# A change to a kernel

A Trainium2 kernel in raw Bass. Each change is traced through the code before it is run; then its result is given, and at the end why.

## The inputs

From the reference program:

~~~python
D_MODEL = 2048
BATCH = 1
SEQ = 256
DEPTH = 2
MIX = D_MODEL
HALF = MIX // 2
HEAD_DIM = 128
N_HEADS = HALF // HEAD_DIM
POOL_WINDOWS = (2, 4, 8, 16)
POOL_GROUPS = len(POOL_WINDOWS)
POOL_GW = HALF // POOL_GROUPS
MOBA_BLOCK = 256
MOBA_TOPK = 3
MOBA_Q_CHUNK = 64
DSA_TOPK_MAX = 256
DSA_IDX_HEADS = 8
DSA_IDX_DIM = 64
DSA_Q_CHUNK = 128
CONV_WIDTH = 31
N_EVEN = (DEPTH + 1) // 2
N_ODD = DEPTH // 2
EVEN_WIDTHS = (HALF, HALF, HALF, HALF, MIX)
EVEN_IN = 4 * HALF + MIX
ODD_WIDTHS = (HALF, HALF, HALF, DSA_IDX_HEADS * DSA_IDX_DIM, DSA_IDX_HEADS, DSA_IDX_DIM, HALF, HALF, MIX)
ODD_IN = 5 * HALF + DSA_IDX_HEADS * DSA_IDX_DIM + DSA_IDX_HEADS + DSA_IDX_DIM + MIX
EPS = 1e-6
NEG_INF = -1e30
kernel_name = 'hybrid_pool_moba_dsa_conformer_trunk'
_drawn_inputs = setup_inputs
def setup_inputs(seed: int = 0) -> dict:
    key = jax.random.key(seed)
    ks = jax.random.split(key, 18)
    f32 = jnp.float32
    def nrm(k, shape, s):
        return jax.random.normal(k, shape, f32) * s
    return {
        'x': nrm(ks[0], (BATCH, SEQ, D_MODEL), 1.0),
        'c': nrm(ks[1], (BATCH, D_MODEL), 1.0),
        'norm_g': 1.0 + nrm(ks[2], (DEPTH, D_MODEL), 0.02),
        'ada_w': nrm(ks[3], (DEPTH, D_MODEL, 3 * D_MODEL), 0.5 * D_MODEL ** -0.5),
        'ada_b': nrm(ks[4], (DEPTH, 3 * D_MODEL), 0.02),
        'w_out': nrm(ks[5], (DEPTH, MIX, D_MODEL), MIX ** -0.5),
        'ev_w_in': nrm(ks[6], (N_EVEN, D_MODEL, EVEN_IN), D_MODEL ** -0.5),
        'pool_w': nrm(ks[7], (N_EVEN, POOL_GROUPS, POOL_GW, POOL_GW), POOL_GW ** -0.5),
        'pool_scale': 1.0 + nrm(ks[8], (N_EVEN, HALF), 0.1),
        'moba_qn': 1.0 + nrm(ks[9], (N_EVEN, HEAD_DIM), 0.02),
        'moba_kn': 1.0 + nrm(ks[10], (N_EVEN, HEAD_DIM), 0.02),
        'od_w_in': nrm(ks[11], (N_ODD, D_MODEL, ODD_IN), D_MODEL ** -0.5),
        'dsa_qn': 1.0 + nrm(ks[12], (N_ODD, HEAD_DIM), 0.02),
        'dsa_kn': 1.0 + nrm(ks[13], (N_ODD, HEAD_DIM), 0.02),
        'conv_w': nrm(ks[14], (N_ODD, CONV_WIDTH, HALF), CONV_WIDTH ** -0.5),
        'conv_b': nrm(ks[15], (N_ODD, HALF), 0.02),
        'conv_ln_g': 1.0 + nrm(ks[16], (N_ODD, HALF), 0.02),
        'conv_ln_b': nrm(ks[17], (N_ODD, HALF), 0.02),
    }
def setup_inputs(seed=0):
    import zlib
    import numpy as np
    out = dict(_drawn_inputs(seed))
    spreads = {}
    factors = {'norm_g': 5.089,
     'ada_b': 2.986,
     'pool_scale': 3.602,
     'moba_qn': 8.0,
     'moba_kn': 8.0,
     'dsa_qn': 8.0,
     'dsa_kn': 8.0,
     'conv_b': 8.0,
     'conv_ln_g': 8.0,
     'conv_ln_b': 8.0}
    for name, (base, spread) in spreads.items():
        noise = np.random.default_rng([zlib.crc32(name.encode()), seed]).standard_normal(out[name].shape)
        drawn = base * np.exp(spread * noise) if base else spread * noise
        out[name] = __import__('jax').numpy.asarray(drawn.astype(out[name].dtype))
    for name, factor in factors.items():
        out[name] = (out[name] * factor).astype(out[name].dtype)
    return out
~~~

## The kernel

This version passes the check below. Parts that the changes do not touch are left out, as marked.

~~~python
from contextlib import ExitStack
import concourse.bass as bass
from concourse import mybir
F32 = mybir.dt.float32
F32R = mybir.dt.float32r
ALU = mybir.AluOpType
ACT = mybir.ActivationFunctionType
AX_X = mybir.AxisListType.X
P = 128
D_MODEL = 2048
SEQ = 256
HALF = D_MODEL // 2
KC = D_MODEL // P
HC = HALF // P
# ... lines 15 to 29 left out
PIECE = 1024
UNITS = D_MODEL // P
GROUP = 4
FIRST = 4 * UNITS
PIECES = [("h", 0, 0), ("h", 0, 1), ("h", 0, 2), ("h", 0, 3), ("h", 1, 0), ("h", 1, 1), ("gate", 0, 0),
# ... lines 35 to 39 left out
WIDE = (12, 8)
# ... lines 41 to 51 left out
def shift_col(layer, j):
    return HC * H_PIECE[layer][j // GROUP] + 4 * (j % GROUP // 2) + 2 + j % 2
def units_at(w):
    first = 4 * UNITS
# ... lines 56 to 71 left out
def build(nc, xT, params, pool_w, w_slabs, ada_units, x1_dram, outT):
    ctx = ExitStack()
    with ctx:
        def sb(name, shape, dt=F32):
            return ctx.enter_context(nc.sbuf_tensor(name, shape, dt))
        def sem(name):
            return ctx.enter_context(nc.semaphore(name))
# ... lines 79 to 82 left out
        acc = sb("acc", [P, 2, PIECE])
# ... lines 84 to 87 left out
        X = sb("X", [P, KC, SEQ])
# ... lines 89 to 99 left out
        ident = sb("ident", [P, P])
        ones = sb("ones", [P, P])
# ... lines 102 to 108 left out
        mod = sb("mod", [P, len(PIECES) * HC])
# ... lines 110 to 113 left out
        ls = sb("ls", [P, 2, QT])
        rl = sb("rl", [P, 2, QT])
        m8 = sb("m8", [P, QT, 8])
        wi = sb("wi", [P, QT, IDX_HEADS])
        lnh = sb("lnh", [P, 2 * HC])
        qgain = sb("qgain", [P, 2])
        ksum = sb("ksum", [P, QT, HC])
        rc = sb("rc", [P, 16])
        psum = [ctx.enter_context(nc.psum_tensor(f"bank{i}", [P, 512], F32)) for i in range(8)]
        Z, S, PT, O, M, XB = psum[0:2], psum[2:4], psum[4], psum[5], psum[6], psum[7]
        squares = SP[:, 0, 0:SEQ]
        VX = V[:].rearrange("p a (b t) -> p (a b) t", t=SEQ)
        KT = X[:, HC:2 * HC, :].rearrange("p a t -> p (a t)").rearrange("p (q n) -> p q n", q=QT)
# ... lines 127 to 133 stand in the diff
        hi_done = sem("hi_done")
        lo_done = sem("lo_done")
        pe_half = sem("pe_half")
        z_free = [sem(f"z_free{i}") for i in range(2)]
        ada_done = sem("ada_done")
        acc_zero = sem("acc_zero")
        mod_sum = sem("mod_sum")
        half_sum = sem("half_sum")
        mod_done = sem("mod_done")
        cexp = sem("cexp")
        const = sem("const")
        pool_self = sem("pool_self")
        dve_seq = sem("dve_seq")
# ... lines 147 to 154 left out
        r_copied = sem("r_copied")
# ... lines 156 to 191 left out
        def unit_slot(n):
            return n % 8 if n < FIRST else n % 4
        def unit_uses(n, t):
            uses = n // 8 + 1 if n < FIRST else FIRST // 8 + (n - FIRST) // 4 + 1
            return uses if t is None else uses + t
        def unit_at(n):
            slot = unit_slot(n)
            if slot < 4:
                return ada[:, slot, :]
            if slot < 6:
                return V[:, slot - 4, :]
            return Y[:, 4 * (slot - 6):4 * (slot - 5), :].rearrange("p a t -> p (a t)")
        def half_slot(w, half):
            return (2 * w + half) % 4
        def half_uses(w, half, t):
            n = (2 * w + half) // 4 + 1
            return n if t is None else n + t
        def x_written(eng, layer, count):
            last = (O0, O1)[layer] + count - 1
            for w in (last - 1, last):
                eng.wait_ge(z_free[w % 2], w // 2 + 2)
        def wide(s):
            return (Z[0], Z[1], S[0], S[1], PT, XB)[s // 2][:, s % 2 * SEQ:(s % 2 + 1) * SEQ]
        def flat(ap):
            return ap.rearrange("p a t -> p (a t)")
        def bank_uses(w, t):
            return w // 2 if t is None else w // 2 + t
        def spare_half(half):
            return Y[:, 4 * half:4 * half + 4, :].rearrange("p a (b n) -> p (a b) n", n=P)
        def load_spare(eng):
            eng.wait_ge(ada_done, FIRST + 4)
            for half in range(2):
                eng.dma_start(spare_half(half), w_slabs[UNSPLIT:UNSPLIT + 1, :, 8 * half:8 * half + 8, :]
                              .rearrange("a p k n -> p (a k) n")).then_inc(y_in[half], 16)
        def load_slab(eng, w, t):
            for half in range(2):
                slot = half_slot(w, half)
                if w == UNSPLIT + 2:
                    eng.wait_ge(pe_half, 2 * (w - 2) + half + 1)
                    eng.sem_inc(raw_in[slot], 16)
                elif w > UNSPLIT:
                    eng.wait_ge(lo_done, 2 * now(w, t) + half + 1)
                    if w == UNSPLIT + 1:
                        eng.wait_ge(pe_half, 2 * w + half + 1)
                elif w >= 2:
                    eng.wait_ge(pe_half, 2 * w + half + 1)
                k0 = K0 if w < V0 else K1
                if k0 <= w < k0 + HC:
                    second = (w - k0) % 2
                    k = 8 * second + 4 * half
                    eng.dma_start(raw[:, slot].rearrange("p (a k) n -> p a (k n)", a=2),
                                  w_slabs[bass.ds(now(w - second, t), 2), :, k:k + 4, :]
                                  .rearrange("a p k n -> p a (k n)")).then_inc(raw_in[slot], 16)
                    continue
                eng.dma_start(raw[:, slot], w_slabs[bass.ds(now(w, t), 1), :, 8 * half:8 * half + 8, :]
                              .rearrange("a p k n -> p (a k) n")).then_inc(raw_in[slot], 16)
        @block.sync
        def _(sp):
            sp.sem_inc(lo_done, 4 + 2 * UNSPLIT)
            sp.sem_inc(ada_done, 4)
            sp.dma_start(par[:], params).then_inc(par_in, 16)
            def load_units(n, count, t):
                for u in range(count):
                    unit = n + u if t is None else n + u + 4 * t
                    if n >= FIRST:
                        sp.wait_ge(ada_done, unit + 1)
                    elif unit >= 8:
# ... lines 259 to 266 stand in the diff
                    sp.wait_ge(ada_done, unit - 3)
                    sp.dma_start(unit_at(unit).rearrange("p (a n) -> p a n", a=2),
# ... lines 269 to 275 stand in the diff
            load_slab(sp, UNSPLIT - 1, None)
            load_spare(sp)
            load_units(*units_at(10), None)
            load_slab(sp, UNSPLIT + 2, None)
            load_slab(sp, UNSPLIT + 1, None)
            load_units(*units_at(11), None)
            load_units(*units_at(12), None)
            def step(w, t):
                load_slab(sp, w + AHEAD, t)
                load_units(*units_at(w), t)
            for w0, w1 in ((13, 14), (14, 22), (22, 34), (34, 48), (48, 62), (62, 72),
                           (72, 91), (91, 99), (99, 110), (110, 125), (125, 131),
# ... lines 288 to 291 left out
                else:
                    run(sp, w0, w1, step)
            for j in range(KC - 4, KC):
                w = O1 + j
                sp.wait_ge(z_free[w % 2], w // 2 + 2)
                sp.dma_start(outT[:, j:j + 1, :], X[:, j:j + 1, :]).then_inc(last_store, 16)
            sp.wait_ge(last_store, 4 * 16)
        @block.gpsimd
        def _(pool):
# ... lines 301 to 305 left out
            pool.memset(acc[:, 0, :], 0.0).then_inc(acc_zero, 1)
            pool.memset(acc[:, 1, :], 0.0).then_inc(acc_zero, 1)
            pool.memset(tab[:], 1.0).then_inc(const, 1)
            pool.memset(ones[:], 1.0).then_inc(const, 1)
            own(pool.memset(ident[:], 0.0))
            pool.affine_select(out=ident[:], in_=ident[:], compare_op=ALU.not_equal, fill=1.0, base=0,
# ... lines 312 to 315 left out
            for c0, c1, q0 in ((0, P, 0), (P, KEYS, P)):
                own(pool.iota(D[:, c0:c1], pattern=[[1, c1 - c0]], base=-q0, channel_multiplier=-1,
                              allow_small_or_imprecise_dtypes=True))
                own(pool.affine_select(out=D[:, c0:c1], in_=D[:, c0:c1], compare_op=ALU.is_ge, fill=-BIG,
                                       base=q0, pattern=[[-1, c1 - c0]], channel_multiplier=1))
            def clear(piece):
                pool.wait_ge(mod_sum, piece - 1)
                pool.memset(acc[:, piece % 2, :], 0.0).then_inc(acc_zero, 1)
# ... lines 324 to 331 left out
            def load_x(layer, m):
                src = xT if layer == 0 else x1_dram
# ... lines 334 to 350 left out
            def store_x(layer, m):
                x_written(pool, layer, 4 * (m + 1))
                pool.dma_start((x1_dram if layer == 0 else outT)[:, 4 * m:4 * m + 4, :],
                               X[:, 4 * m:4 * m + 4, :]).then_inc(store[m], 16)
# ... lines 355 to 358 left out
            pool.dma_start(PW, pool_w).then_inc(pw_in, 16)
# ... lines 360 to 368 left out
            for c0, c1, q0 in ((0, P, 0), (P, KEYS, P)):
                pool.affine_select(out=PTs[:, 0, c0:c1], in_=PTs[:, 0, c0:c1], compare_op=ALU.is_ge,
                                   fill=NEG_INF, base=q0, pattern=[[-1, c1 - c0]],
# ... lines 372 to 399 left out
        def _(act):
# ... lines 401 to 423 left out
            def square_x(i, j):
                if i >= 2:
                    act.wait_ge(stat_done, i - 1)
                act.activation(T[:, i % 2, :], X[:, j, :], ACT.Square).then_inc(sq_done, 1)
            def full_h(chunks):
                for j in chunks:
                    col = shift_col(0, j)
                    act.wait_ge(xr_done, j + 1)
                    act.activation(X[:, j, :], X[:, j, :], ACT.Identity, bias=mod[:, col:col + 1])\
                       .then_inc(h_done, 1)
                    act.wait_ge(h_done, j + 1)
                    act.activation(hhi[:, j, :], X[:, j, :], ACT.Copy).then_inc(hhi_done, 1)
            def upper_h(layer, chunks):
                for j in chunks:
                    col = shift_col(layer, j)
                    act.wait_ge(xr_done, KC * layer + j + 1)
                    act.activation(hhi[:, j, :], X[:, j, :], ACT.Identity, bias=mod[:, col:col + 1])\
# ... lines 441 to 444 left out
            def evict_qk(w, t, q0, kind, layer):
                product(w, t)
                gain = qgain[:, layer:layer + 1] if kind == "q" else 1.0
                act.activation(X[:, bass.ds(now(w, t) - q0, 1), :].rearrange("p a t -> p (a t)"),
                               Z[w % 2][:, 0:SEQ], ACT.Copy, scale=gain)
                act.activation(T[:, w % 2, :], Z[w % 2][:, 0:SEQ], ACT.Square).then_inc(z_free[w % 2], 1)
            def evict_k(w, k0):
                pair = (w - k0) // 2
                if (w - k0) % 2:
                    product(w, None)
                    bank = Z[(k0 + pair) % 2]
                    act.activation(KT[:, :, 2 * P * pair:2 * P * (pair + 1)],
                                   bank[:].rearrange("p (a b) -> p a b", a=QT), ACT.Copy)
# ... lines 458 to 460 left out
                    for n in range(4):
                        q, h = n // 2, 2 * pair + n % 2
                        ins = act.activation(SG[:, q, n % 2 * P:(n % 2 + 1) * P], bank[:, n * P:(n + 1) * P],
# ... lines 464 to 487 left out
            def attend(layer, i):
# ... lines 489 to 499 left out
                if 0 <= i - 1 < HC:
# ... lines 501 to 504 left out
                    act.activation(PTs[:, a % 2, :], PT[:, 0:KEYS], ACT.Copy).then_inc(pt_copied, 1)
                if 0 <= i - 2 < HC:
                    a = HC * layer + i - 2
                    act.wait_ge(pv_done, a + 1)
                    act.activation(X[:, i - 2, :], O[:, 0:SEQ], ACT.Copy).then_inc(o_copied, 1)
                if 0 <= i < HC:
                    a = HC * layer + i
                    act.wait_ge(max_done, a + 1)
                    for q, (c0, c1) in enumerate(((0, P), (P, KEYS))):
                        e = act.activation(SP[:, a % 2, c0:c1], SP[:, a % 2, c0:c1], ACT.Exp,
                                           bias=nm[:, a % 2, q:q + 1], accum_out=ls[:, a % 2, q:q + 1])
                        e.then_inc(exp_done, 1)
            def pool_evict(g):
                act.wait_ge(pool_mm, g + 1)
                for o in range(2):
                    j = 2 * g + o
                    act.activation(Y[:, j, :], PT[:, o * SEQ:(o + 1) * SEQ], ACT.Copy,
                                   scale=par[:, C_PSC + j:C_PSC + j + 1]).then_inc(pool_out, 1)
            def warm(func):
                act.activation(tab[:], tab[:], func)
            act.wait_ge(par_in, 16)
            act.activation(ctmp[:], par[:, C_C:C_C + KC], ACT.Exp, scale=-1.0).then_inc(cexp, 1)
            for l in range(2):
                own(act.activation(qgain[:, l:l + 1], par[:, C_QK + 2 * l:C_QK + 2 * l + 1], ACT.Copy,
                                   scale=float(P) ** -0.5))
            act.activation(lnh[:], par[:, C_LG:C_LG + 2 * HC], ACT.Copy, scale=0.5).then_inc(act_seq, 1)
# ... lines 531 to 545 stand in the diff
                    load_slab(act, w, None)
            full_h(range(12, 14))
            full_h(range(14, 16))
            hi(12, None)
            act.wait_ge(pe_half, 2 * WIDE[0] + 4)
            act.wait_ge(hlo_done, KC)
            for s in range(8):
                read = act.activation(U[:, s, PAD:PAD + SEQ], wide(s), ACT.Copy)
                if s < 4:
                    read.then_inc(z_free[s // 2], 3)
                else:
                    read.then_inc(s_read, 1)
                if s == 1:
                    hi(13, None)
            for i in range(4):
                act.activation(X[:, i, :], wide(8 + i), ACT.Copy, scale=qgain[:, 0:1])
# ... lines 562 to 588 left out
            def square_new(j, t):
# ... lines 590 to 592 left out
                act.activation(T[:, j % 2, :], flat(X[:, bass.ds(now(j, t), 1), :]), ACT.Square)\
# ... lines 594 to 693 left out
                    act.wait_ge(ln_sub, 1)
                    act.activation(U[:, :, 0:SEQ], Y[:], ACT.Square).then_inc(ln_sq, 1)
                if w in (115, 116):
                    normed(range(2 * (w - 115), 2 * (w - 114)))
            for w in (117, 118):
                step_g(w, None, G1, 1)
                normed(range(2 * (w - 115), 2 * (w - 114)))
            run(act, 119, O1, lambda w, t: step_g(w, t, G1, 1))
            round_gated(O1 - 1, None, G1, 1)
            hi(O1 + AHEAD, None)
            run(act, O1 + 1, N_SLABS - AHEAD, lambda w, t: hi(w + AHEAD, t))
        @block.tensor
        def _(pe):
# ... lines 707 to 715 stand in the diff
                for half in range(2):
                    s = half_slot(w, half)
                    pe.wait_ge(lo_done, 2 * now(w, t) + half + 1 + 4)
                    for k in range(8):
                        c = 8 * half + k
                        if gated_last is not None and c >= KC - 2:
                            pe.wait_ge(glo_done, gated_last - KC + c + 1)
                        mm(out, whi[:, s, k, :], ahi[:, c, :], start=(c == 0), stop=False)
                        mm(out, whi[:, s, k, :], alo[:, c, :], start=False, stop=False)
                        last = mm(out, wlo[:, s, k, :], ahi[:, c, :], start=False, stop=(c == KC - 1))
                        if between is not None and c < KC - 1:
                            between(c)
                    last.then_inc(pe_half, 1)
            def slab_both(w, t, gated_last=None, between=None):
                out = Z[w % 2]
                pe.wait_ge(z_free[w % 2], bank_uses(w, t) + 1)
                for half in range(2):
                    s = half_slot(w, half)
                    pe.wait_ge(lo_done, 2 * now(w, t) + half + 1 + 4)
                    for k in range(8):
# ... lines 736 to 738 left out
                        if c:
                            mm(out[:, 0:SEQ], wlo[:, s, k, :], ghi[:, c, :], start=False, stop=False,
                               skip_group_check=True)
                        last = mm(out[:], whi[:, s, k, :], flat(both_g[:, c]), start=(c == 0), stop=(c == KC - 1),
                                  skip_group_check=True)
                        if c == 0:
                            mm(out[:, 0:SEQ], wlo[:, s, k, :], ghi[:, c, :], start=False, stop=False,
# ... lines 746 to 749 left out
            def wide_chunk(layer, w0, c):
                count = WIDE[layer]
                pe.wait_ge(hhi_done, KC * layer + c + 1)
                for s in range(count):
                    half, k = (count * c + s) // 8, (count * c + s) % 8
# ... lines 755 to 757 left out
                    mm(wide(s), whi[:, slot, k, :], hhi[:, c, :], start=(c == 0 and s % 2 == 0), stop=False,
                       skip_group_check=True)
                    mm(wide(s), wlo[:, slot, k, :], hhi[:, c, :], start=False, stop=False, skip_group_check=True)
                pe.wait_ge(hlo_done, KC * layer + c + 1)
                for s in range(count):
                    half, k = (count * c + s) // 8, (count * c + s) % 8
                    last = mm(wide(s), whi[:, half_slot(w0, half), k, :], hlo[:, c, :], start=False,
# ... lines 765 to 767 left out
            def unsplit_chunk(c):
                pe.wait_ge(h_done, c + 1)
                for s in range(WIDE[0]):
# ... lines 771 to 774 left out
                    last = mm(wide(s), raw[:, slot, k, :], X[:, c, :], start=(c == 0 and s % 2 == 0), stop=(c == KC - 1),
# ... lines 776 to 782 left out
            def by_token(bank, chunk, first, last):
                for q in range(QT):
                    ins = mm(bank[:, q:q + 1], chunk[:, q * P:(q + 1) * P], ones[:, 0:1],
                             start=(first and q == 0), stop=last, skip_group_check=True)
                return ins
            def x_stat(i, runtime=None):
                pe.wait_ge(sq_done, (i if runtime is None else runtime) + 1)
                by_token(M, T[:, i % 2, :], i % KC == 0, i % KC == KC - 1).then_inc(stat_done, 1)
            def spread_token(i):
                pe.wait_ge(diag_ready, i + 1)
                for q in range(QT):
                    ins = mm(XB[:, q * P:(q + 1) * P], ones[:], KD[:, q, :], start=True, stop=True)
                ins.then_inc(spread, 1)
            def reduce_part(p, j, half=False):
                if j == 0 and not half:
                    pe.wait_ge(ada_done, UNITS * (p + 1) + 4)
                    if p >= 1:
                        pe.wait_ge(mod_done, p)
                    if p >= 6:
                        pe.wait_ge(o_copied, HC if p < 10 else 2 * HC)
                ins = mm(O[:, j:j + 1], acc[:, p % 2, j * P:(j + 1) * P], ones[:, 0:1], start=True, stop=True)
                if j == HC - 1:
                    ins.then_inc(mod_sum, 1)
                return ins
            def reduce_piece(p):
                for j in range(HC):
                    reduce_part(p, j)
            def with_piece(p):
                return lambda c: c < HC and reduce_part(p, c)
            def qk_stats(w, t, q0):
                pe.wait_ge(z_free[w % 2], bank_uses(w, t) + 2)
                for q in range(QT):
                    ins = mm(M[:, bass.ds(q * KC + now(w, t) - q0, 1)], T[:, w % 2, q * P:(q + 1) * P],
                             ones[:, 0:1], start=True, stop=True)
                ins.then_inc(qk_stat, 1)
            def pool_product(g):
                if g == 0:
                    pe.wait_ge(pw_in, 16)
# ... lines 821 to 823 left out
                for o in range(2):
                    for k in range(2):
                        ins = mm(PT[:, o * SEQ:(o + 1) * SEQ], PW[:, g, k, o * P:(o + 1) * P],
                                 Y[:, 2 * g + k, :], start=(k == 0), stop=(k == 1))
                ins.then_inc(pool_mm, 1)
            def slab_v(w, v0, keys=False):
                pair, second = (w - v0) // 2, (w - v0) % 2
                b = (v0 + pair) % 2
                bank = Z[b]
                if not second:
                    pe.wait_ge(z_free[b], (v0 + 1 - b) // 2 + 1 + 2 * (pair // 2))
                for half in range(2):
                    s = half_slot(w, half)
                    pe.wait_ge(lo_done, 2 * w + half + 1 + 4)
                    for k in range(4):
# ... lines 839 to 843 left out
                        for q in range(QT):
                            out, tokens = bank[:, q * SEQ:(q + 1) * SEQ], slice(q * P, (q + 1) * P)
                            if keys:
                                out = out.rearrange("p (a n) -> p a n", a=2)
                            mm(out, hhi[:, c, tokens], upper, start=(c == 0 and q == 0), stop=False,
                               skip_group_check=True)
                            mm(out, hlo[:, c, tokens], upper, start=False, stop=False, skip_group_check=True)
                            last = mm(out, hhi[:, c, tokens], lower, start=False, stop=(c == KC - 1),
                                      skip_group_check=True)
                    last.then_inc(pe_half, 1)
            def attend(layer, v0, w):
                i = w - v0 - 3
                if 0 <= i + 1 < HC:
# ... lines 857 to 860 left out
                    for q in range(QT):
                        ins = nc.tensor.transpose(M[:, q * P:(q + 1) * P], KD[:, q, :], ident[:])
                    ins.then_inc(kb_done, 1)
                if 0 <= i < HC:
# ... lines 865 to 871 left out
                    mm(S[a % 2][:, 0:P], X[:, i, 0:P], keys[:, 0, :], start=True, stop=True)
                    mm(S[a % 2][:, P:KEYS].rearrange("p (a n) -> p a n", a=2), X[:, i, P:SEQ], keys,
                       start=True, stop=True)\
                        .then_inc(scored, 1)
                if 0 <= i - 1 < HC:
# ... lines 877 to 882 left out
                    for keys in range(0, KEYS, P):
                        ins = nc.tensor.transpose(PT[:, keys:keys + P], SP[:, a % 2, keys:keys + P], ident[:])
                    ins.then_inc(pt_done, 1)
                if 0 <= i - 2 < HC:
# ... lines 887 to 893 left out
                    mm(O[:, 0:SEQ], V[:, 0, h * P:(h + 1) * P], PTs[:, a % 2, 0:SEQ], start=True, stop=False)
                    mm(O[:, P:SEQ], V[:, 1, h * P:(h + 1) * P], PTs[:, a % 2, SEQ:KEYS],
                       start=False, stop=True).then_inc(pv_done, 1)
            def logits(hh):
                c, p0 = hh // 2, IDX_DIM * (hh % 2)
                keys = KW if p0 == 0 else KI
                if hh == 0:
                    pe.wait_ge(z_free[KW1 % 2], KW1 // 2 + 2)
                    pe.wait_ge(s_read, 8)
                if hh == 1:
                    pe.wait_ge(ki_in, 16)
                if hh >= 2:
                    pe.wait_ge(relu, hh - 1)
                mm(S[hh % 2][:, 0:P], QI[p0:p0 + IDX_DIM, c, 0:P], keys[p0:p0 + IDX_DIM, 0:P],
                   start=True, stop=True)
# ... lines 909 to 920 stand in the diff
                if not half:
                    ins.then_inc(half_sum, 1)
# ... lines 923 to 932 stand in the diff
                    reduce_half(p, 1)
                unsplit_chunk(c)
            unsplit_chunk(12)
            unsplit_chunk(13)
# ... lines 937 to 943 stand in the diff
                def step(w, t):
                    slab_h(w, t)
                    qk_stats(w - 1, t, q0)
                return step
            slab_h(12, None)
            for i in range(4):
                pe.wait_ge(q_read, i + 1)
                for q in range(QT):
                    ins = mm(M[:, q * KC + i:q * KC + i + 1], (T, SG)[i // 2][:, i % 2, q * P:(q + 1) * P],
                             ones[:, 0:1], start=True, stop=True)
                ins.then_inc(qk_stat, 1)
            slab_h(13, None)
# ... lines 956 to 959 left out
            for w in range(K0, V0):
# ... lines 961 to 965 left out
                if w == 20:
                    reduce_piece(4)
            for w in range(V0, G0 + 5):
                if w == V0 + 4:
                    reduce_piece(5)
# ... lines 971 to 986 left out
            by_token(M, squares, True, False)
# ... lines 988 to 993 left out
            keep_warm(4)
            spread_token(1)
            keep_warm(6)
            pe.wait_ge(s_added, HC)
            for c in range(KC):
                if c == 2 * GROUP:
                    reduce_piece(9)
# ... lines 1001 to 1005 left out
            for q in range(QT):
                ins = nc.tensor.transpose(XB[:, q * P:(q + 1) * P], KW[:, q * P:(q + 1) * P], ident[:])
# ... lines 1008 to 1016 left out
            for w in range(V1, 117):
# ... lines 1018 to 1027 left out
                if w == 110:
                    pe.wait_ge(conv_seq, N_TAPS)
                    for j in range(HC):
                        ins = mm(XB[:, 0:SEQ], ones[:], Y[:, j, :], start=(j == 0), stop=(j == HC - 1))
                    ins.then_inc(mean_mm, 1)
                if w == 114:
                    spread_token(2)
# ... lines 1035 to 1042 left out
        def _(dve):
# ... lines 1044 to 1056 left out
            def add_units(first, count, t):
                for u in range(count):
                    unit = first + u if t is None else first + u + 4 * t
                    p = first // UNITS
                    k = unit - UNITS * p
                    dve.wait_ge(ada_in[unit_slot(first + u)], 16 * unit_uses(first + u, t))
                    dve.wait_ge(ada_done, unit + 4)
                    dve.scalar_tensor_tensor(acc[:, p % 2, :], unit_at(first + u), cact[:, bass.ds(k, 1)],
                                             acc[:, p % 2, :], ALU.mult, ALU.add).then_inc(ada_done, 1)
            def units(w, t):
                first, count = units_at(w)
                if count:
                    if t is None and first % UNITS == 0:
                        dve.wait_ge(acc_zero, first // UNITS + 1)
                    add_units(first, count, t)
            def half_units(first, count):
                for unit in range(first, first + count):
                    u, p, half = unit % UNITS, unit // UNITS, PIECE // 2
                    out = acc[:, p % 2, PIECE // 2 * (u // 8):PIECE // 2 * (u // 8 + 1)]
                    k = 2 * (u % 8)
                    dve.wait_ge(ada_in[unit_slot(unit)], 16 * unit_uses(unit, None))
                    dve.wait_ge(ada_done, unit + 4)
                    seq(dve.scalar_tensor_tensor(out, unit_at(unit)[:, 0:half], cact[:, k:k + 1], out,
                                                 ALU.mult, ALU.add))
                    settle()
                    dve.scalar_tensor_tensor(out, unit_at(unit)[:, half:], cact[:, k + 1:k + 2], out,
                                             ALU.mult, ALU.add).then_inc(ada_done, 1)
            def keep_cols(p, c0, c1):
                return dve.tensor_tensor(mod[:, p * HC + c0:p * HC + c1], O[:, c0:c1],
                                         par[:, C_ADAB + p * HC + c0:C_ADAB + p * HC + c1], ALU.add)
            def keep_piece(p, first=0):
                dve.wait_ge(mod_sum, p + 1)
                keep_cols(p, first, HC).then_inc(mod_done, 1)
            def gain_cols(layer, g, h0, h1):
                p, j = H_PIECE[layer][g], GROUP * g + 2 * h0
                col = C_NORM + KC * layer + j
                scales = mod[:, p * HC + 4 * h0:p * HC + 4 * h1].rearrange("p (h c) -> p h c", c=4)[:, :, 0:2]
                out, gain = (a.rearrange("p (h c) -> p h c", c=2) for a in (
                    hgain[:, j:j + 2 * (h1 - h0)], par[:, col:col + 2 * (h1 - h0)]))
                return dve.scalar_tensor_tensor(out, scales, 1.0, gain, ALU.add, ALU.mult)
            def make_gain(layer, g, h0=0):
                dve.wait_ge(mod_done, H_PIECE[layer][g] + 1)
                gain_cols(layer, g, h0, 2).then_inc(gain_ready, 1)
            def rsqrt(i, cols, src, count, keys=None):
                a, s, r, y = (st[:, k, 0:cols] for k in (0, 1, 2, 3))
                if keys is not None:
                    parts = a.rearrange("p (q n) -> p q n", q=QT)
                    seq(dve.tensor_scalar(parts[:, :, HC:KC], keys, 1.0 / count, EPS, ALU.mult, ALU.add))
                    a, src = parts[:, :, 0:HC], src.rearrange("p (q n) -> p q n", q=QT)[:, :, 0:HC]
                    settle()
                dve.tensor_scalar(a, src, 1.0 / count, EPS, ALU.mult, ALU.add).then_inc(var_ready, 1)
                a = st[:, 0, 0:cols]
                dve.wait_ge(root_done, i + 1)
                seq(dve.reciprocal(r, s))
                settle()
                seq(dve.tensor_tensor(y, r, r, ALU.mult))
                settle()
                seq(dve.scalar_tensor_tensor(st[:, 4, 0:cols], y, -0.5, a, ALU.mult, ALU.mult))
                settle()
                seq(dve.scalar_tensor_tensor(rr[:, 0:cols], st[:, 4, 0:cols], 1.5, r, ALU.add, ALU.mult))
                settle()
            def token_diag():
                for q in range(QT):
# ... lines 1120 to 1126 stand in the diff
                factors = (DS[:, 0, 0:SEQ], XB[:, 0:SEQ])[layer]
                dve.scalar_tensor_tensor(X[:, j, :], X[:, j, :], hgain[:, j:j + 1], factors,
                                         ALU.mult, ALU.mult).then_inc(xr_done, 1)
            def lower_h(layer, j):
                col = shift_col(layer, j)
                dve.wait_ge(xr_done, KC * layer + j + 1)
                dve.wait_ge(hhi_done, KC * layer + j + 1)
                if layer == 0:
                    dve.tensor_tensor(hlo[:, j, :], X[:, j, :], hhi[:, j, :].bitcast(F32), ALU.subtract)\
                       .then_inc(hlo_done, 1)
                    return
                dve.scalar_tensor_tensor(hlo[:, j, :], X[:, j, :], mod[:, col:col + 1],
                                         hhi[:, j, :].bitcast(F32), ALU.add, ALU.subtract).then_inc(hlo_done, 1)
            def make_h(layer, chunks, lead=2):
                for i in range(len(chunks) + lead):
                    if i < len(chunks):
                        norm_x(layer, chunks[i])
                    if i >= lead:
                        lower_h(layer, chunks[i - lead])
            def gate(w, t, g0, layer):
                i = KC * layer + now(w, t) - g0
                half, j = (w - g0) // HC, now(w, t) - g0 - HC * ((w - g0) // HC)
                src = (Y, X)[half] if layer == 0 else (X, Y)[half]
# ... lines 1150 to 1153 left out
                if src is X and t is None:
# ... lines 1155 to 1164 left out
            def add_x(w, t, o0, layer):
# ... lines 1166 to 1171 left out
                out, factor = flat(X[:, bass.ds(j, 1), :]), mod[:, bass.ds(gcol + j, 1)]
# ... lines 1173 to 1205 left out
            def attend(layer, i):
                if 0 <= i + 1 < HC:
                    a = HC * layer + i + 1
                    dve.wait_ge(kb_done, a + 1)
                    dve.tensor_scalar(KT[:, :, (i + 1) * P:(i + 2) * P],
                                      M[:, 0:SEQ].rearrange("p (q n) -> p q n", q=QT),
                                      par[:, C_QK + 2 * layer + 1:C_QK + 2 * layer + 2], None,
                                      ALU.mult).then_inc(kmul, 1)
                if 0 <= i < HC:
# ... lines 1215 to 1219 left out
                    for q, (c0, c1) in enumerate(((0, P), (P, KEYS))):
                        ins = dve.scalar_tensor_tensor(SP[:, a % 2, c0:c1], S[a % 2][:, c0:c1],
                                                       rr[:, KC * q + i:KC * q + i + 1], DS[:, a % 2, c0:c1],
# ... lines 1223 to 1227 left out
                if 0 <= i < HC:
                    settle()
                    dve.wait_ge(s_added, a0(layer, i) + 1)
                    for q, (c0, c1) in enumerate(((0, P), (P, KEYS))):
                        ins = dve.tensor_reduce(nm[:, i % 2, q:q + 1], SP[:, i % 2, c0:c1], AX_X, ALU.max,
# ... lines 1233 to 1239 left out
            def divide(layer, i):
                if 0 <= i < HC:
# ... lines 1242 to 1245 left out
                    for q, (c0, c1) in enumerate(((0, P), (P, KEYS))):
                        ins = dve.tensor_scalar(SP[:, i % 2, c0:c1], SP[:, i % 2, c0:c1], rl[:, i % 2, q:q + 1],
# ... lines 1248 to 1259 left out
                        dve.wait_ge(conv_seq, taps[0] - 1)
                        ins = dve.scalar_tensor_tensor(Y[:, j, :], U[:, j, k:k + SEQ], par[:, wcol:wcol + 1],
                                                       Y[:, j, :], ALU.mult, ALU.add)
                    ins.then_inc(conv_seq, 1)
                    taps[0] += 1
            dve.wait_ge(cexp, 1)
            seq(dve.tensor_scalar(ctmp[:], ctmp[:], 1.0, None, ALU.add))
            settle()
            seq(dve.reciprocal(ctmp[:], ctmp[:]))
            settle()
            seq(dve.tensor_tensor(cact[:], ctmp[:], par[:, C_C:C_C + KC], ALU.mult))
            dve.wait_ge(const, 5)
# ... lines 1272 to 1278 stand in the diff
                settle()
                norm_x(0, GROUP * p)
                norm_x(0, GROUP * p + 1)
            def second_half(p):
                keep_piece(p, first=4)
# ... lines 1284 to 1308 stand in the diff
            dve.wait_ge(acc_zero, 4)
            half_units(48, 1)
            second_half(2)
            half_units(49, 7)
            half_units(56, 1)
            for j in range(6):
                lower_h(0, j)
            first_half(3)
            half_units(57, 7)
            second_half(3)
            for j in range(6, 14):
                lower_h(0, j)
# ... lines 1321 to 1343 left out
            keep_piece(4)
            run(dve, 22, V0, plain)
            def attention_step(w, v0, g0, layer, more=None):
# ... lines 1347 to 1349 left out
                if w == v0:
# ... lines 1351 to 1353 left out
                    rsqrt(2 * layer + 1, 2 * KC, M[:, 0:2 * KC], P, ksum[:])
# ... lines 1355 to 1362 left out
            for w in range(V0, G0 + 5):
                if w == V0 + 5:
                    keep_piece(5)
# ... lines 1366 to 1372 left out
            for w in range(37, O0):
                if w == 43:
                    keep_piece(6)
# ... lines 1376 to 1393 left out
            keep_piece(7)
# ... lines 1395 to 1406 left out
            for g in range(2):
                make_gain(1, g)
            add_x(63, None, O0, 0)
            dve.wait_ge(stat_done, 2 * KC)
            rsqrt(2, QT, M[:, 0:QT], D_MODEL)
# ... lines 1412 to 1414 left out
            keep_piece(8)
            make_gain(1, 2)
# ... lines 1417 to 1426 left out
            keep_piece(9)
            make_gain(1, 3)
# ... lines 1429 to 1457 left out
            for w in range(AB1 + WIDE[1], 117):
# ... lines 1459 to 1489 left out
                if 86 <= w < 94:
# ... lines 1491 to 1496 left out
                    for q, (c0, c1) in enumerate(((0, P), (P, KEYS))):
                        dve.scalar_tensor_tensor(PTs[:, 0, c0:c1], SP[:, hh % 2, c0:c1], wi[:, q, hh:hh + 1],
                                                 PTs[:, 0, c0:c1], ALU.mult, ALU.add).then_inc(score, 1)
                if 94 <= w < 98:
                    if w == 94:
                        dve.wait_ge(score, 2 * IDX_HEADS)
                    for r in range(2):
                        for q, (c0, c1) in enumerate(((0, P), (P, KEYS))):
                            seq(dve.max(m8[:, q, :], PTs[:, r, c0:c1]))
                        settle()
                        for q, (c0, c1) in enumerate(((0, P), (P, KEYS))):
                            seq(dve.match_replace(PTs[:, 1 - r, c0:c1], m8[:, q, :], PTs[:, r, c0:c1], -3e38))
# ... lines 1509 to 1520 left out
            for half in range(2):
                w0 = O1 + HC * half
                dve.wait_ge(xr_in[2 * half], 32)
                if not half:
                    keep_piece(10)
                if half:
                    lo(w0 + AHEAD, None)
                    keep_piece(11)
# ... lines 1529 to 1538 left out
def kernel(**inputs):
# ... lines 1540 to 1567 left out
    def piece(a, kind, layer, n):
# ... lines 1569 to 1571 left out
        for at in (GROUP * P * n, GROUP * P * n + 2 * P):
            parts += [a[layer][..., D_MODEL + at:D_MODEL + at + 2 * P], a[layer][..., at:at + 2 * P]]
        return np.concatenate(parts, axis=-1)
    def two_rows(units):
        return units.reshape(UNITS // 2, 2, P, 2, PIECE // 2).transpose(3, 0, 2, 1, 4).reshape(UNITS, P, PIECE)
    pieces = [piece(inputs["ada_w"], *which).reshape(UNITS, P, PIECE) for which in PIECES]
# ... lines 1578 to 1585 left out
    arrays = {
        "xT": inputs["x"][0].T.reshape(KC, P, SEQ).transpose(1, 0, 2),
# ... lines 1588 to 1601 left out
~~~

## The check

Each version is built for the chip and then run in the instruction-level simulator with its race detector on. The run must end, and the outputs must be finite and agree with the reference within bounds. A version can fail by a data race, a semaphore race, a deadlock, NaN or inf, wrong values, a read of memory that it has not written, or a refusal by the build. The simulator fills memory that was never written with NaN and refuses most reads of bytes that still belong to an earlier tile.

## Change 1, to the kernel above

~~~diff
--- before.py
+++ after.py
@@ -127,7 +127,8 @@
         PW = V[:].rearrange("p a (b c) -> p (a b) c", c=512).rearrange("p g (k n) -> p g k n", k=2)
         poolA, poolB = (t[:].rearrange("p a b -> p (a b)")[:, 0:2 * (SEQ + 16)].rearrange("p (c t) -> p c t", c=2)
                         for t in (SP, PTs))
-        par_in, x_in, pw_in = sem("par_in"), sem("x_in"), sem("pw_in")
+        par_in, pw_in = sem("par_in"), sem("pw_in")
+        x_in = [sem(f"x_in{i}") for i in range(2)]
         raw_in = [sem(f"raw_in{i}") for i in range(4)]
         y_in = [sem(f"y_in{i}") for i in range(2)]
         ada_in = [sem(f"ada_in{i}") for i in range(8)]
@@ -259,8 +260,10 @@
                         sp.wait_ge(ada_done, unit - 3)
                     sp.dma_start(unit_at(n + u), ada_units[bass.ds(unit, 1)].rearrange("a p n -> p (a n)"))\
                       .then_inc(ada_in[unit_slot(n + u)], 16)
-            load_units(0, 6, None)
-            sp.dma_start(X[:], xT).then_inc(x_in, 16)
+            load_units(0, 8, None)
+            for part in range(2):
+                sp.dma_start(X[:, HC * part:HC * (part + 1), :], xT[:, HC * part:HC * (part + 1), :])\
+                  .then_inc(x_in[part], 16)
             def load_halves(p):
                 for n in range(UNITS):
                     unit, half, u = UNITS * p + n, n // 8, n % 8
@@ -269,7 +272,7 @@
                                  ada_units[UNITS * p + 2 * u:UNITS * p + 2 * u + 2, :,
                                            PIECE // 2 * half:PIECE // 2 * (half + 1)]
                                  .rearrange("a p n -> p a n")).then_inc(ada_in[unit_slot(unit)], 16)
-            load_units(6, 2 * UNITS - 6, None)
+            load_units(8, 2 * UNITS - 8, None)
             load_halves(2)
             load_units(3 * UNITS, UNITS, None)
             load_slab(sp, UNSPLIT - 2, None)
@@ -531,15 +534,16 @@
             n[0] += 1
             act.wait_ge(const, 1)
             warm(ACT.Sqrt)
-            act.wait_ge(x_in, 16)
             for j in range(KC):
+                if j % HC == 0:
+                    act.wait_ge(x_in[j // HC], 16)
                 square_x(j, j)
             root(0, QT)
-            act.wait_ge(ada_in[unit_slot(12)], 16 * unit_uses(12, None))
-            load_slab(act, 0, None)
-            load_slab(act, 1, None)
             act.wait_ge(spread, 1)
             act.activation(DS[:, 0, 0:SEQ], XB[:, 0:SEQ], ACT.Copy).then_inc(r_copied, 1)
+            for w in range(2):
+                act.wait_ge(ada_in[unit_slot(14 + w)], 16 * unit_uses(14 + w, None))
+                load_slab(act, w, None)
             for c0, c1, slabs in ((0, 2, (2,)), (2, 4, (3, 4)), (4, 8, (5, 6)), (8, 10, (7,)), (10, 12, (8, 9))):
                 full_h(range(c0, c1))
                 for w in slabs:
@@ -707,9 +711,9 @@
             for b in range(2):
                 pe.sem_inc(z_free[b], 1)
             mm = nc.tensor.matmul
-            def keep_warm(count, bank=PT):
+            def keep_warm(count, out=PT[:, 0:P]):
                 for _ in range(count):
-                    mm(bank[:, 0:P], ones[:], ident[:], start=True, stop=True)
+                    mm(out, ones[:], ident[:], start=True, stop=True)
             def slab(w, t, ahi, alo, gated_last=None, between=None):
                 out = Z[w % 2][:, 0:SEQ]
                 pe.wait_ge(z_free[w % 2], bank_uses(w, t) + 1)
@@ -909,12 +913,16 @@
                 mm(S[hh % 2][:, P:KEYS], QI[p0:p0 + IDX_DIM, c, P:SEQ], keys[p0:p0 + IDX_DIM, :],
                    start=True, stop=True).then_inc(logit, 1)
             pe.wait_ge(const, 3)
+            keep_warm(80, O[:, SEQ:SEQ + P])
             for i in range(KC):
                 x_stat(i)
+            keep_warm(8, O[:, SEQ:SEQ + P])
+            spread_token(0)
+            keep_warm(24, O[:, SEQ:SEQ + P])
             halved = (2, 3)
             def reduce_half(p, half):
-                pe.wait_ge(ada_done, UNITS * p + 8 * (half + 1) + 4)
-                if not half:
+                pe.wait_ge(ada_done, UNITS * p + 8 * (half + 1) + 4 if p in halved else UNITS * (p + 1) + 4)
+                if not half and p:
                     pe.wait_ge(mod_done, p)
                 for j in range(4 * half, 4 * half + 4):
                     ins = reduce_part(p, j, half=True)
@@ -923,10 +931,9 @@
             for c in range(12):
                 p = c // GROUP
                 if c % GROUP == 0 and p not in halved:
-                    reduce_piece(p)
-                    if p == 0:
-                        spread_token(0)
-                    keep_warm(6, M)
+                    reduce_half(p, 0)
+                    reduce_half(p, 1)
+                    keep_warm(6, M[:, 0:P])
                 if c % GROUP == GROUP - 1 and p + 1 in halved:
                     reduce_half(p + 1, 0)
                 if c % GROUP == 1 and p in halved:
@@ -937,7 +944,7 @@
             pe.wait_ge(ada_done, UNITS * 4 + 4)
             for j in range(4, HC):
                 reduce_part(3, j)
-            keep_warm(6, M)
+            keep_warm(6, M[:, 0:P])
             unsplit_chunk(14)
             unsplit_chunk(15)
             def slab_stat(q0):
@@ -1120,7 +1127,7 @@
                     ins = dve.tensor_scalar(KD[:, q, :], ident[:], rr[:, q:q + 1], None, ALU.mult)
                 ins.then_inc(diag_ready, 1)
             def norm_x(layer, j):
-                if layer or j not in (8, 9, 12, 13):
+                if layer or j % GROUP >= 2:
                     dve.wait_ge(gain_ready, 4 * layer + j // GROUP + 1)
                 if layer and j % 4 == 0:
                     dve.wait_ge(store[j // 4], 16)
@@ -1272,7 +1279,7 @@
             seq(dve.reciprocal(rc[:], rc[:]))
             settle()
             def first_half(p):
-                dve.wait_ge(half_sum, (2, 3).index(p) + 1)
+                dve.wait_ge(half_sum, p + 1)
                 seq(keep_cols(p, 0, 4))
                 settle()
                 seq(gain_cols(0, p, 0, 1))
@@ -1284,25 +1291,21 @@
                 make_gain(0, p, h0=1)
                 norm_x(0, GROUP * p + 2)
                 norm_x(0, GROUP * p + 3)
-            def whole(p):
-                keep_piece(p)
-                make_gain(0, p)
-                for j in range(GROUP * p, GROUP * (p + 1)):
-                    norm_x(0, j)
             dve.wait_ge(acc_zero, 1)
-            add_units(0, 16, None)
+            add_units(0, 12, None)
             dve.wait_ge(stat_done, KC)
             rsqrt(0, QT, M[:, 0:QT], D_MODEL)
             token_diag()
+            add_units(12, 4, None)
+            dve.wait_ge(r_copied, 1)
+            first_half(0)
+            second_half(0)
             dve.wait_ge(acc_zero, 2)
-            add_units(UNITS, 1, None)
-            dve.wait_ge(r_copied, 1)
-            whole(0)
-            add_units(UNITS + 1, 15, None)
+            add_units(UNITS, 16, None)
             dve.wait_ge(acc_zero, 3)
-            half_units(2 * UNITS, 1)
-            whole(1)
-            half_units(2 * UNITS + 1, 7)
+            first_half(1)
+            second_half(1)
+            half_units(2 * UNITS, 8)
             half_units(2 * UNITS + 8, 1)
             first_half(2)
             half_units(2 * UNITS + 9, 7)
~~~

### Trace

1. The hunks in order.
   - `x_in` becomes a list of two semaphores.
   - sync: units 0 to 7 load first, then X in two halves of 8 chunks, then units 8 to 31.
   - scalar: each half of the squares waits for its own `x_in`. Slabs 0 and 1 load after the DS copy, behind `ada_in` of units 14 and 15.
   - tensor: `keep_warm` takes an access pattern. 80, 8 and 24 products go to bank O, columns 256 to 383, and `spread_token(0)` moves up.
   - tensor: `reduce_half` gets another wait for pieces 0 and 1, and two calls replace `reduce_piece(p)`.
   - The remaining `keep_warm` calls in the hunks name `M[:, 0:P]`.
   - vector: the `norm_x` wait condition and the `half_sum` count change. `whole` goes, and `first_half`/`second_half` run for pieces 0 and 1. Units 12 to 15 follow `token_diag`.

2. X and `x_in`. Half 0 covers chunks 0 to 7 and half 1 covers 8 to 15. The scalar loop waits at j=0 and at j=8, each for 16, with one DMA per semaphore. The vector engine writes X only after `stat_done` reaches KC, and each statistic waits for its square, so both halves have landed by then. Closed.

3. Unit slots. Slots are n % 8 below 64, so units 0 to 7 take eight different slots. Unit 8 waits for `ada_done` 5; the count starts at 4, so that means unit 0 was consumed. Unit 15 waits for 12, which unit 7 supplies. Vector consumes units 0 to 11 before waiting for `stat_done`. Unit 11 needs only unit 3 consumed, so nothing circles back.

4. Moved slab loads. Scalar waits for slot 6 at `unit_uses(14)` = 2, that is 32, and slot 7 likewise. Unit 14 loads at `ada_done` 11 and unit 15 at 12, both reached by the first twelve additions. The spread awaited before them needs `diag_ready` from `token_diag`, which follows those twelve. No cycle.

5. New warm-up products. Do they disturb sums in O? `reduce_part` writes O columns 0 to 7 with `start=True, stop=True`, so no accumulation is open there for the warm-ups to clear. The 112 products precede every `reduce_part` on the tensor queue, and the first vector read of O follows `half_sum`. Operands `ones` and `ident` sit behind the unchanged wait on `const` 3. Fine.

6. Bank M. Are the token sums overwritten before they are read? `keep_warm(6, M[:, 0:P])` follows `spread_token(0)`, which waits for `diag_ready`. That comes from `token_diag`, after `rsqrt(0, ...)` has read M. Ordered.

7. Counts of the halves. `half_sum` now rises once per piece 0, 1, 2, 3, so the wait for p + 1 is right. `mod_sum` still rises at j = 7, and `keep_piece(p, first=4)` still raises `mod_done` once per piece. `make_gain` raises `gain_ready` once. `norm_x` for j % 4 of 0 or 1 relies on `first_half`, where `seq(gain_cols(0, p, 0, 1))` and `settle()` precede it; j % 4 of 2 or 3 waits for `gain_ready`. The shift columns for j = 0, 1 are 2 and 3, inside `keep_cols(p, 0, 4)`. These values are written before use.

8. Does anything deadlock? Tensor at c=0 waits for `ada_done` 20, met by sixteen additions. At c=4 it waits for 36 and `mod_done` 1; vector performs `second_half(0)` and then sixteen additions, so both arrive. Vector's wait for `acc_zero` 3 needs `clear(2)`, which needs `mod_sum` 1. At c=7, `reduce_half(2, 0)` needs 44 and `mod_done` 2, both supplied before `first_half(2)`. The chain advances.

9. Bank O within piece 0. Tensor issues `reduce_half(0, 0)`: products into O columns 0 to 3, the last with `ins.then_inc(half_sum, 1)`. Then comes `reduce_half(0, 1)`, whose only wait is `pe.wait_ge(ada_done, ... else UNITS * (p + 1) + 4)`, that is 20, already met. The line `if not half and p:` adds nothing for half 1, and `reduce_part(..., half=True)` skips its own waits. So columns 4 to 7 of O are written at once.

10. Meanwhile vector runs `dve.wait_ge(half_sum, p + 1)` with 1 and then `keep_cols(0, 0, 4)`, which reads `O[:, 0:4]`. The bytes differ, but the bank and all four quadrants are the same. Is there any wait ordering that read with the four products? Vector's next wait on the tensor engine, `mod_sum`, lies in `second_half`, after the read. Tensor has no wait on anything vector does after the read until `mod_done` for piece 1. Nothing orders them.

11. The Trainium skill's PSUM page says a TensorE write and a VectorE read in one bank and quadrant at once raise `PSUM_COLLISION`, even at disjoint columns, and that hardware does not arbitrate. The read is released just as the four products start, so overlap is likely.

12. Do pieces 2 and 3 show the same exposure? For p=2, `reduce_half(2, 1)` waits for 32 + 16 + 4 = 52. Vector reaches 52 only with `half_units(2 * UNITS + 9, 7)`, issued after `first_half(2)`, whose `seq(keep_cols(...))` and `settle()` precede its later steps. Piece 3 waits for 68, after `half_units(57, 7)`, likewise past `first_half(3)`. There the count orders write after read. Pieces 0 and 1 finish all sixteen units before the first half is summed, so the count orders nothing.

13. Piece 1 repeats the fault: `reduce_half(1, 1)` waits for 36, equal to half 0's wait, while vector reads O columns 0 to 3 after `half_sum` 2. The removed `reduce_piece(p)` had one signal, `mod_sum`, after all eight columns, so the earlier version did not expose this.

14. Ranking. Values, counts and progress hold up; the unordered accesses to bank O at piece 0 come first. Columns do not overlap, so a detector that looked only at bytes would stay silent, which is the remaining doubt. The forecast is a data race in the form of a PSUM bank conflict between `reduce_half(0, 1)` and `keep_cols(0, 0, 4)`.

Verdict before the run: it fails with a data race (chance of passing: 14 in 100).

### Result

The version failed with a data race.

~~~text
PsumBankConflict: PSUM bank conflict (core 0): DVE READ(bank5) and the earlier PE WRITE(bank5) both use PSUM bank 5, partitions 0-31, and nothing orders them: the earlier instruction is PE instruction #154 and engine DVE is only synchronized with PE instructions through #150.
Prior Instruction I-2924 :  PE Matmult out=[dt.float32@bank5_set+7:[[512, 128], [1, 1]]] in=[dt.float32@ones_set:[[128, 128], [1, 1]], dt.float32@acc_set+896:[[2048, 128], [1, 128]]] start_tensor_calc=True stop_tensor_calc=True tile_size=(128, 128) tile_position=(0, 0)  update:S[mod_sum]++1
Current Instruction I-8658 : DVE TensorTensor wait:S[half_sum]>=1 out=[dt.float32@mod_set:[[96, 128], [1, 4]]] in=[dt.float32@bank5_set:[[512, 128], [1, 4]], dt.float32@par_set+48:[[428, 128], [1, 4]]] op=AluOpType.add  update:S[dve_seq]++1
~~~

## Trying a fix

Steps 9 to 13 found it. DVE is ordered only through PE #150, the `half_sum` product; nothing orders #154, the `mod_sum` product at `acc` +896, which writes bank5, before `keep_cols(0, 0, 4)` reads it. Pieces 0 and 1 must read after `mod_sum`; pieces 2 and 3 may keep `half_sum`.

~~~diff
--- before.py
+++ after.py
@@ -1280,5 +1280,5 @@
             settle()
             def first_half(p):
-                dve.wait_ge(half_sum, p + 1)
+                dve.wait_ge(half_sum if p in (2, 3) else mod_sum, p + 1)
                 seq(keep_cols(p, 0, 4))
                 settle()
~~~

For pieces 0 and 1 the first read of O now follows all eight products, and the next products there wait for `mod_done` 1 or 2, raised after both reads. The tensor queue reaches `mod_sum` without needing anything from `first_half` of the same piece, so no cycle forms. `half_sum` still reaches 3 and 4 for the later pieces. The remaining risk is a fault elsewhere in the change that this conflict stopped the run from showing; the traced counts make that less likely. Chance of passing: 86 in 100.

The patched version passed the check.

The run confirms that waiting for `mod_sum` orders both halves' products before vector's first read. It was not run on a chip. The patch cures the fault, but pieces 0 and 1 give up the early read of columns 0 to 3 beside the second half's products. "Pieces 0 and 1 must read after `mod_sum`" is too strong: putting the second half's sums and their read in another free bank would also do.

## Why change 1 failed

Two engines' accesses to one PSUM bank and quadrant need an order even where their columns are disjoint; that rule is the message's and the Trainium skill's PSUM page's. Before the change, pieces 0 and 1 were read only after all eight columns. On a chip (not run) an actual overlap would raise `PSUM_COLLISION` and can spoil the read, by that page.

The trace in hindsight. Steps 9 and 10 decided it.

Step 10 has a false sentence: "Tensor has no wait on anything vector does after the read until `mod_done` for piece 1". `unsplit_chunk(0)` waits for `h_done` 1, which scalar gives after `xr_done` 1, raised by vector's `norm_x` after the read. The four products are issued before that wait, so the finding stands.

The result settles step 14's doubt: for two engines' accesses to PSUM the detector goes by bank and partitions, not bytes. Step 13's repeat in piece 1 was not reached by the failing run; the patched version covers it through `p in (2, 3)`, which sends pieces 0 and 1 to `mod_sum`. Step 12 relies on `seq` and `settle`, whose bodies are left out.

To carry over. When a PSUM result is split so that one half is read early, check that the other half's products use another bank, use other quadrants of the same bank, or wait for something that shows the read complete; a second wait with the same count as the first adds no order. Where none of these holds, the read has to wait for both halves.
